# A change to a kernel

A Trainium2 kernel in raw Bass. Each change is traced through the code before it is run; then its result is given, and at the end why.

## The inputs

From the reference program:

~~~python
D_MODEL = 1024
BATCH = 1
SEQ = 256
DEPTH = 2
CHUNK = 64
NORM_EPS = 1e-6
ROPE_BASE = 10000.0
RET_HEADS = 4
RET_DK = 128
RET_DV = 128
RET_QK_W = RET_HEADS * RET_DK
RET_W = RET_HEADS * RET_DV
RET_GN_EPS = 1e-5
RWKV_HEAD = 64
RWKV_HEADS = 8
RWKV_W = RWKV_HEADS * RWKV_HEAD
RWKV_DECAY_LORA = 64
RWKV_AAA_LORA = 64
RWKV_GATE_LORA = 160
RWKV_GN_EPS = 64e-5
RWKV_SPLITS = (RWKV_W, 2 * RWKV_W, 3 * RWKV_W, 3 * RWKV_W + RWKV_DECAY_LORA, 3 * RWKV_W + RWKV_DECAY_LORA + RWKV_AAA_LORA)
RWKV_COLS = 3 * RWKV_W + RWKV_DECAY_LORA + RWKV_AAA_LORA + RWKV_GATE_LORA
MLA_HEADS = 8
MLA_Q_LORA = 256
MLA_KV_LORA = 128
MLA_NOPE = 64
MLA_ROPE = 32
MLA_V = 64
MLA_W = MLA_HEADS * MLA_V
Q_BLOCK = 128
N_BRANCH = 3
BRANCH_W = 512
IN_SIZES = (RET_QK_W, RET_QK_W, RET_W, RET_W, RWKV_COLS, MLA_Q_LORA, MLA_KV_LORA + MLA_ROPE, N_BRANCH * D_MODEL)
IN_SPLITS = tuple(np.cumsum(IN_SIZES)[:-1].tolist())
IN_COLS = sum(IN_SIZES)
D_FF = 2816
N_EXPERTS = 8
TOP_K = 2
~~~

The reference program's inputs, by name, type and shape:

~~~text
x: float32 [1, 256, 1024]
positions: int32 [1, 256]
attn_norm: float32 [2, 1024]
w_in: float32 [2, 1024, 7360]
rwkv_mu: float32 [2, 1824]
rwkv_w0: float32 [2, 512]
rwkv_w2: float32 [2, 64, 512]
rwkv_a0: float32 [2, 512]
rwkv_a2: float32 [2, 64, 512]
rwkv_g2: float32 [2, 160, 512]
rwkv_k_k: float32 [2, 512]
rwkv_k_a: float32 [2, 512]
rwkv_r_k: float32 [2, 8, 64]
rwkv_lnx_w: float32 [2, 512]
mla_q_norm: float32 [2, 256]
mla_w_qb: float32 [2, 256, 768]
mla_kv_norm: float32 [2, 128]
mla_w_kvb: float32 [2, 128, 1024]
w_branch: float32 [2, 3, 512, 1024]
w_o: float32 [2, 1024, 1024]
ffn_norm: float32 [2, 1024]
ffn_w_gate: float32 [1, 1024, 2816]
ffn_w_up: float32 [1, 1024, 2816]
ffn_w_down: float32 [1, 2816, 1024]
moe_router: float32 [1, 1024, 8]
moe_w_gate: float32 [1, 8, 1024, 3584]
moe_w_up: float32 [1, 8, 1024, 3584]
moe_w_down: float32 [1, 8, 3584, 1024]
final_norm: float32 [1024]
~~~

## The kernel

This version passes the check below. Parts that the changes do not touch are left out, as marked.

~~~python
import numpy as np
import concourse.bass as bass
from concourse import mybir
F32 = mybir.dt.float32
I32 = mybir.dt.int32
ALU = mybir.AluOpType
ACT = mybir.ActivationFunctionType
AX = mybir.AxisListType
P = 128
SEQ, D, DEPTH, CHUNK = 256, 1024, 2, 64
T = SEQ // P
KD = D // P
RH, RW = 4, 512
NH, HD, W = 8, 64, 512
LORA = 288
# ... lines 16 to 19 left out
DECAY = float(np.exp(-0.5))
EPS = 1e-6
RING = 3
BANKS = 8
# ... lines 24 to 31 left out
C_RET, C_RWKV, C_MLA, C_GATE = 0, 2048, 2048 + RWCOLS, 2048 + RWCOLS + MLAC
def constants():
    i = np.arange(P)
    same = (i[:, None] // CHUNK) == (i[None, :] // CHUNK)
    s, t = i[:, None], i[None, :]
    c = {"ident": np.eye(P)}
    c["ones"] = np.ones((P, P))
    c["upto"] = (s <= t)
    c["chunk_upto"] = (s <= t) & same
    c["chunk_sel"] = np.stack([i < CHUNK, i >= CHUNK], 1)
    sc, tc = s % CHUNK, np.arange(CHUNK)[None, :]
    strict, incl = sc < tc, sc <= tc
    c["pair_mask"] = np.concatenate([-1.0 * strict, incl, -1.0 * strict, incl], 1)
    b = DIAG
    lv = []
    while b < CHUNK:
        lv.append((sc // (2 * b) == tc // (2 * b)) & ((sc // b) % 2 == 1) & ((tc // b) % 2 == 0))
        b *= 2
    c["levels"] = np.concatenate([x.astype(np.float64) for x in lv], 1)
    c["same_block"] = (s // DIAG == t // DIAG)
    c["chunk_block"] = (sc // DIAG == tc // DIAG)
    c["in_block"] = (i[:, None] % DIAG == np.arange(DIAG)[None, :])
    c["block_parity"] = np.stack([i // DIAG % 2 == 0, i // DIAG % 2 == 1], 1)
    g = np.arange(SEQ)
    lg = np.log(1.0 - 2.0 ** (-5.0 - np.arange(RH)))
    ret = []
    for h in range(RH):
        m = np.exp(lg[h] * np.abs(g[None, :] - i[:, None])) * 128 ** -0.5
        ret.append(m * (i[:, None] // CHUNK <= g[None, :] // CHUNK))
    c["ret_mask"] = np.concatenate(ret, 1)
    c["mla_mask"] = np.where(i[None, :] // CHUNK <= i[:, None] // CHUNK, 0.0, -1e30)
    c["slots"] = np.tile(np.arange(P, dtype=np.float64), (P, 1))
    f32 = np.float32
    inv = [f32(1.0) / (f32(10000.0) ** (np.arange(0, d, 2, dtype=f32) / f32(d))) for d in (128, ROPE)]
    c["inv_freq"] = np.tile(np.concatenate(inv), (P, 1))
    c["experts"] = np.tile(np.arange(NE, dtype=np.float64), (P, 1))
    c["earlier"] = np.tile((np.arange(NE)[None, :] < np.arange(NE)[:, None]).reshape(1, -1), (P, 1))
    out, at = {}, 0
    for k, v in c.items():
        v = v.astype(np.float32)
        out[k] = (at, v.shape[1])
        at += v.shape[1]
    return out, np.ascontiguousarray(np.concatenate([v.astype(np.float32) for v in c.values()], 1))
CONST_AT, CONST = constants()
LEVELS = int(np.log2(CHUNK // DIAG))
VECTORS = ["mu", "w0", "a0", "k_k", "k_a", "r_k", "lnx"]
VEC_AT = {"mu": (0, RWCOLS)}
# ... lines 79 to 84 stand in the diff
TWO_PI += [_c2, float(np.float32(_left - _c2))]
ROUND = 1.5 * 2 ** 23
BRANCHES = (0, 2, 1)
def panels():
    out = []
    for l in range(DEPTH):
# ... lines 91 to 100 left out
IN_PANELS = [(C_RWKV + 1536, LORA), (C_RWKV, 512), (C_RWKV + 512, 512), (C_RWKV + 1024, 512),
             (0, 512), (512, 512), (1024, 512), (1536, 512), (C_MLA, MLAC)]
FFN_COLS = [512] * 5 + [256]
# ... lines 104 to 163 left out
JOB_AT = {n: i for i, (n, _) in enumerate(JOBS)}
def place_jobs():
    bank_of, before, last = {}, {}, {b: -1 for b in range(BANKS)}
    for k, (name, _) in enumerate(JOBS):
# ... lines 168 to 176 left out
BANK_OF, BEFORE = place_jobs()
ITEM = moe_jobs()
ITEM_AT = {n: i for i, (n, _) in enumerate(ITEM)}
PANELS = panels()
# ... lines 181 to 188 left out
class Own:
# ... lines 190 to 192 left out
    def step(self, ins, sem=None):
        sem = sem or self.step_sem
        self.count[id(sem)] = self.count.get(id(sem), 0) + 1
        ins.then_inc(sem, 1)
        self.last = (sem, self.count[id(sem)])
# ... lines 198 to 203 left out
class Signals:
    def __init__(self, nc):
        new = nc.alloc_semaphore
        self.ident_loaded = new("ident_loaded")
        self.const_loaded = new("const_loaded")
# ... lines 209 to 215 stand in the diff
        self.i_hi_ready = new("i_hi_ready")
        self.i_lo_ready = new("i_lo_ready")
        self.i_half_used = new("i_half_used")
        self.i_x_hi_ready = new("i_x_hi_ready")
        self.i_x_lo_ready = new("i_x_lo_ready")
# ... lines 221 to 283 left out
        self.y_pairs_done = new("y_pairs_done")
        self.route_exp = new("route_exp")
        self.route_diff = new("route_diff")
        self.mask_ready = new("mask_ready")
        self.items_ready = new("items_ready")
# ... lines 289 to 296 stand in the diff
        size = -(-int(np.prod(shape[1:])) * 4 // 32) * 32
        if where is None:
            where = at[0]
            at[0] += size
        return nc.alloc_sbuf_tensor_at(name, shape, dt, offset=where)
    h = sb("h", [P, T, D])
    hnT_at = at[0]
    hnT = sb("hnT", [P, KD, SEQ])
    hn_at = at[0]
    hn = sb("hn", [P, T, D])
    y_ret = sb("y_ret", [P, T, W], where=hn_at)
    y_mla = sb("y_mla", [P, T, W], where=hn_at + 4096)
    ring_at = at[0]
# ... lines 310 to 317 stand in the diff
    pos_f = sb("pos_f", [P, T])
    stat = sb("stat", [P, 8, 16])
    den = sb("den", [P, NH, T])
    smax = sb("smax", [P, NH, T])
    decay_end = sb("decay_end", [P, T, 4, 2])
    router = sb("router", [P, KD, NE])
    E = at[0]
    vec = sb("vec", [P, VEC_COLS])
    pr_at = at[0]
    pr = sb("pr", [P, T, RWCOLS])
    scratch = at[0]
# ... lines 329 to 333 left out
    ec_at = at[0]
# ... lines 335 to 339 left out
    B = at[0]
# ... lines 341 to 343 left out
    ix_hi = sb("ix_hi", [P, KD, SEQ], F32R, where=ec_at - 4096)
    ix_lo = sb("ix_lo", [P, KD, SEQ], F32R, where=ec_at + 4096)
# ... lines 346 to 348 left out
    mkT = [sb(f"mkT{g}", [P, 4, SEQ], where=w) for g, w in enumerate((B + 8192, B + 24576))]
# ... lines 350 to 371 left out
    merged = sb("merged", [P, T, D], where=B)
    sigs = [sb(f"sig{n}", [P, 2, T, 512], where=w) for n, w in enumerate((E, E + 8192, ec_at))]
# ... lines 374 to 377 left out
    gT_hi = sb("gT_hi", [P, KD, SEQ], F32R, where=B + 16384)
    gT_lo = sb("gT_lo", [P, KD, SEQ], F32R, where=B + 8192)
    gT = sb("gT", [P, KD, SEQ], where=hnT_at)
    k_hi = [sb(f"k_hi{n}", [P, QUARTER], F32R, where=w) for n, w in enumerate(
        (B + 24576, B + 28672, B + 32768, B + 36864, B + 40960, scratch + 8192, B + 53248, ec_at - 4096))]
    gx_hi = sb("gx_hi", [P, KD, SEQ], F32R, where=B + 16384)
    gx_lo = sb("gx_lo", [P, KD, SEQ], F32R, where=hnT_at)
    g_hi = [sb(f"g_hi{n}", [P, QUARTER], F32R, where=w) for n, w in enumerate(
# ... lines 386 to 390 left out
    fxT = sb("fxT", [P, KD, SEQ], where=B + 45056)
    f_hi = sb("f_hi", [P, 4, HALF], F32R, where=pr_at)
    fx_hi = sb("fx_hi", [P, KD, SEQ], F32R, where=hnT_at)
    fx_lo = sb("fx_lo", [P, KD, SEQ], F32R, where=ec_at)
# ... lines 395 to 397 left out
    xg_hi = sb("xg_hi", [P, KD, P], F32R, where=X + 49152)
    xg_lo = sb("xg_lo", [P, KD, P], F32R, where=X + 53248)
# ... lines 400 to 406 left out
    ey_hi = sb("ey_hi", [P, D], F32R, where=X + 97280)
    ey_lo = sb("ey_lo", [P, D], F32R, where=X + 108544)
# ... lines 409 to 415 left out
    fin = sb("fin", [P, T, D], where=X)
    fgain = sb("fgain", [P, D], where=X + 104448)
# ... lines 418 to 429 left out
    banks = [nc.alloc_psum_tensor(f"bank{i}", [P, 512], F32) for i in range(BANKS)]
    s = Signals(nc)
    x_loaded = [nc.alloc_semaphore(f"x{t}_loaded") for t in range(T)]
    slot_loaded = [nc.alloc_semaphore(f"slot{i}_loaded") for i in range(RING)]
# ... lines 434 to 438 left out
    NPAN = len(PANELS)
    def product(eng, job):
        eng.wait_ge(s.product_ready, JOB_AT[job] + 1)
        return banks[BANK_OF[job]]
# ... lines 443 to 445 left out
    def used_up(n):
        kind, l, j, _ = PANELS[n]
        if kind == "ffn_down" and j < 5:
            return s.f_half_used, 12 + 2 * (j + 1)
        job = {"in": f"in{j}_1.{l}", "ffn_gate": f"fg{j}1.0", "ffn_up": f"fu{j}1.0", "ffn_down": "fd11.0",
               "lora": f"g1.{l}", "mla": f"mk11.{l}", "gate": f"gt{2 * j + 1}.{l}",
               "branch": f"br{j}11.{l}", "o": f"o{j}1.{l}"}[kind]
        return s.product_ready, JOB_AT[job] + 1
    FIRST_FFN = next(m for m, p in enumerate(PANELS) if p[0] == "ffn_gate")
    def ffn_half(q, ring=ring):
        width = FFN_COLS[q // 4] * 4 if q < 24 else FFN_COLS[(q - 24) // 2] // P * D // 2
        return ring[:, (FIRST_FFN + q // 2) % RING, width * (q % 2):width * (q % 2) + width], width
    NIN = 2 * len(IN_PANELS)
    def in_half(l, q, ring=ring):
        width = IN_PANELS[q // 2][1] * KD // 2
        return ring[:, (PANELS.index(("in", l, q // 2, 1))) % RING, width * (q % 2):width * (q % 2) + width], width
# ... lines 462 to 471 left out
    def g_quarter(l, n, ring=ring):
        return ring[:, PANELS.index(("gate", l, n // 4, 1)) % RING, QUARTER * (n % 4):QUARTER * (n % 4) + QUARTER]
# ... lines 474 to 478 left out
    def g_panel_loaded(eng, l, n):
        if n % 4 == 0:
            m = PANELS.index(("gate", l, n // 4, 1))
            eng.wait_ge(slot_loaded[m % RING], panel_loaded(m))
    def k_quarter(l, n, ring=ring):
        m = PANELS.index((("branch", l, 1, 1), ("o", l, 1, 1))[n // 4])
        return ring[:, m % RING, QUARTER * (n % 4):QUARTER * (n % 4) + QUARTER], m
    def ahead(eng, job):
        eng.wait_ge(s.product_ready, len(JOBS) + AHEAD - (len(ITEM) - 1 - ITEM_AT[job]))
        return banks[ITEM_AT[job] % BANKS]
    def half_used(q, item):
        before, q = (1, q + 2 * EP) if q < 0 else (0, q)
# ... lines 491 to 495 left out
    def panel_loaded(n):
        return 16 * sum(PANELS[m][3] for m in range(n + 1) if m % RING == n % RING)
    def rows(w):
        return w.rearrange("(p c) n -> p c n", p=P)
# ... lines 500 to 503 left out
    @block.sync
    def _(sp):
        sp.dma_start(cst[:, 0:P], const[:, 0:P]).then_inc(s.ident_loaded, 16)
        sp.dma_start(h[:, 0, :], x[0, 0:P, :]).then_inc(x_loaded[0], 16)
# ... lines 508 to 515 stand in the diff
                sp.wait_ge(*used_up(n - RING))
            slot = ring[:, n % RING, :]
            sem = slot_loaded[n % RING]
            def cols(w, c0, width):
# ... lines 520 to 526 stand in the diff
            elif kind == "lora":
                sp.dma_start(slot[0:64, 0:512], rwkv_w2[l]).then_inc(sem, 16)
                sp.dma_start(slot[64:128, 0:512], rwkv_a2[l]).then_inc(sem, 16)
                sp.dma_start(slot[:, 512:1024], rwkv_g2[l, 0:128, :]).then_inc(sem, 16)
                sp.dma_start(slot[0:32, 1024:1536], rwkv_g2[l, 128:160, :]).then_inc(sem, 16)
            elif kind == "mla":
                sp.dma_start(slot[:, 0:1536].rearrange("p (c n) -> p c n", c=2), rows(mla_w_qb[l])).then_inc(sem, 16)
                sp.dma_start(slot[:, 1536:2560], mla_w_kvb[l]).then_inc(sem, 16)
            elif kind == "branch":
                cols(w_branch[l, j], 0, D)
            elif kind == "o":
                cols(w_o[l], 512 * j, 512)
            elif kind == "ffn_gate":
                cols(ffn_w_gate[0], 512 * j, FFN_COLS[j])
            elif kind == "ffn_up":
                cols(ffn_w_up[0], 512 * j, FFN_COLS[j])
            else:
                cols(ffn_w_down[0, 512 * j:512 * j + FFN_COLS[j], :], 0, D)
        def expert_panels(e, item):
            for m in range(EP):
                i = (NPAN + m) % RING
                if m < RING:
                    sp.wait_ge(*used_up(NPAN - RING + m))
                sp.wait_ge(s.lo_ready, item * (2 * EP) + (2 * RING + 2 * (m - RING + 1)))
                if m < 14:
                    w = (moe_w_gate, moe_w_up)[m % 2][0, bass.ds(e, 1), :, 512 * (m // 2):512 * (m // 2) + 512]
                    k, order = KD, "o (c p) n -> p (o c) n"
                else:
                    w = moe_w_down[0, bass.ds(e, 1), 512 * (m - 14):512 * (m - 14) + 512, :]
                    k, order = 4, "o (p c) n -> p (o c) n"
                sp.dma_start(ring[:, i, :].rearrange("p (c n) -> p c n", c=k),
                             w.rearrange(order, p=P)).then_inc(slot_loaded[i], 16)
        with sp.Fori(0, SURE) as item:
            expert_panels(item, item)
        sp.wait_ge(s.items_ready, 1)
        n_items = sp.value_load(items[0:1, 24:25], min_val=SURE, max_val=SURE + 3)
        with sp.If(n_items > SURE):
            with sp.Fori(SURE, n_items) as item:
                e = sp.value_load(items[0:1, bass.ds(item + 12, 1)], min_val=0, max_val=NE - 1)
                expert_panels(e, item)
            sp.nop()
        with sp.Else():
            sp.nop()
        sp.wait_ge(s.lo_ready, n_items * (2 * EP) + (2 * RING + 2 * (1 - RING)))
        sp.dma_start(ring[:, NPAN % RING, :].rearrange("p (c n) -> p c n", c=KD),
                     moe_w_gate[0, 0, :, 0:512].rearrange("(c p) n -> p c n", p=P)).then_inc(slot_loaded[NPAN % RING], 16)
        for t in range(T):
            sp.wait_ge(s.fin_ready, t + 1)
            sp.dma_start(out[0, t * P:(t + 1) * P, :], fin[:, t, :]).then_inc(s.out_stored, 16)
        sp.wait_ge(s.out_stored, 16 * T)
    @block.gpsimd
    def _(pool):
        for t in range(T):
            pool.dma_start(pos_i[:, t:t + 1], positions[:, t * P:(t + 1) * P].rearrange("a p -> p a"))\
                .then_inc(s.pos_loaded, 16)
        pool.dma_start(router[:], moe_router[0].rearrange("(c p) n -> p c n", p=P)).then_inc(s.router_loaded, 16)
# ... lines 583 to 593 left out
        for l in range(DEPTH):
            if l:
                pool.wait_ge(s.merged_done, 2 * T * l)
            for name, w in (("mu", rwkv_mu[l]), ("w0", rwkv_w0[l]), ("a0", rwkv_a0[l]), ("k_k", rwkv_k_k[l]),
                            ("k_a", rwkv_k_a[l]), ("r_k", rwkv_r_k[l].rearrange("h d -> (h d)")),
                            ("lnx", rwkv_lnx_w[l])):
# ... lines 600 to 639 left out
        pool.dma_start(fgain[:], final_norm.partition_broadcast(P)).then_inc(s.fgain_loaded, 16)
    @block.scalar
    def _(act):
# ... lines 643 to 650 left out
            act.wait_ge(s.var_ready, T * m + t + 1)
            own.step(A.activation(factor(m, t), factor(m, t), ACT.Sqrt), s.root_ready)
        def copy_out(job, dst, cols=None, rows_=P, scale=1.0):
            b = product(act, job)
            src = b[0:rows_, 0:cols or 512]
# ... lines 656 to 677 stand in the diff
                elif l and q < 2:
                    act.wait_ge(s.f_half_used, 18 + 4 * q)
                own.step(A.activation(i_hi[:, (q + 1) % 4, 0:width], src, ACT.Copy), s.i_hi_ready)
            if l:
                in_hi(0)
                in_hi(1)
            for t in range(T):
# ... lines 685 to 687 left out
                for u in range(2):
                    four, tok = slice(4 * u, 4 * u + 4), slice(t * P, (t + 1) * P)
# ... lines 690 to 697 left out
            for j, (c0, width) in enumerate(IN_PANELS):
# ... lines 699 to 703 left out
                for t in range(T):
                    if j < 4:
                        o = 1536 if j == 0 else 512 * (j - 1)
                        dst = pr[:, t, o:o + width]
                    elif j < 8:
# ... lines 709 to 711 left out
                    copy_out(f"in{j}_{t}.{l}", dst, width, scale=factor(2 * l, t))
# ... lines 713 to 716 left out
                if j < 4:
# ... lines 718 to 720 left out
                    act.dma_start(prev[16:P, :, o:o + width], pr[15:P - 1, :, o:o + width])\
                        .then_inc(shift_loaded[j], 16)
                    act.dma_start(prev[1:16, :, o:o + width], pr[0:15, :, o:o + width])\
                        .then_inc(shift_loaded[j], 16)
                    act.dma_start(prev[0:1, 1, o:o + width], pr[P - 1:P, 0, o:o + width])\
# ... lines 726 to 746 left out
            copy_out(f"g0.{l}", gg[:, 0, :])
            own.step(A.activation(gx_hi[:], hnT[:], ACT.Copy), s.gx_hi_ready)
            copy_out(f"g1.{l}", gg[:, 1, :])
            for t in range(T):
# ... lines 751 to 757 stand in the diff
                    ins = A.activation(cT[:, i, t * P:(t + 1) * P], b[:, i * P:(i + 1) * P], ACT.Copy,
                                       scale=mgain[:, l, i:i + 1])
                    own.step(ins) if i < 2 else own.free(ins, f"cT{t}.{l}")
            read_out(act, f"z1.{l}")
# ... lines 762 to 821 left out
            def gn_root(m, c0):
                act.wait_ge(s.gn_var_ready, 3 * l + m + 1)
                own.step(A.activation(stat[:, 4, c0:c0 + 8], stat[:, 4, c0:c0 + 8], ACT.Sqrt), s.gn_root_ready)
            def turned_tile(t):
                b, tok = product(act, f"yT1{t}.{l}"), slice(t * P, (t + 1) * P)
# ... lines 827 to 835 left out
            def merged_high(t):
                own.settle()
                for u in range(2):
                    part = slice(4 * u, 4 * u + 4), slice(t * P, (t + 1) * P)
                    own.step(A.activation(gT_hi[:, part[0], part[1]], gT[:, part[0], part[1]], ACT.Copy),
# ... lines 841 to 895 left out
            def ffn_high(q):
                src, width = ffn_half(q)
# ... lines 898 to 902 left out
                own.step(A.activation(f_hi[:, q % 4, 0:width], src, ACT.Copy), s.f_hi_ready)
# ... lines 904 to 952 left out
        def gathered_hi(eng_wait):
            for u in range(2):
                b = eng_wait(f"gx{u}")
                for i in range(4):
                    ins = A.activation(xg_hi[:, 4 * u + i, :], b[:, i * P:(i + 1) * P], ACT.Copy,
                                       scale=gains[:, 1, 1, 4 * u + i:4 * u + i + 1])
# ... lines 959 to 966 left out
        with act.Fori(0, n_items) as item:
            def item_product(job, back=0):
                act.wait_ge(s.product_ready, item * len(ITEM) + (len(JOBS) + AHEAD + ITEM_AT[job] + 1 - back))
                return banks[ITEM_AT[job] % BANKS]
            def hi(q):
                if q % 2 == 0:
                    m = q // 2
                    i = (NPAN + m) % RING
                    before = 16 * sum(PANELS[n][3] for n in range(NPAN) if n % RING == i)
# ... lines 976 to 1002 left out
        def last_product(job):
            act.wait_ge(s.product_ready, n_items * len(ITEM) + (len(JOBS) + AHEAD + ITEM_AT[job] + 1 - len(ITEM)))
            return banks[ITEM_AT[job] % BANKS]
# ... lines 1006 to 1012 left out
    def _(pe):
# ... lines 1014 to 1016 left out
        def bank(job):
            k = BEFORE[job]
            if k >= 0:
                e = JOBS[k][1]
                pe.wait_ge(freed[e], freed_count(k, e))
            return banks[BANK_OF[job]]
        def panel(kind):
            n = used[0]
            assert PANELS[n][0] == kind, (n, PANELS[n], kind)
# ... lines 1026 to 1028 left out
        def panel_of(kind, l, j):
            n = PANELS.index((kind, l, j, 1))
# ... lines 1031 to 1035 left out
        def transpose_rows(job, src, t, u, blocks=False):
            b = bank(job)
            for i in range(4):
                n = 4 * u + i
                cols = slice(n * P, n * P + P) if blocks else slice(n, D, KD)
                ins = TR(b[:, i * P:(i + 1) * P], src[:, t, cols], ident)
# ... lines 1042 to 1047 left out
        def project(job, lhs, slot, k, width, t, c0=0, row=None):
            b = bank(job)
            w = slot[:, 0:k * (row or width)].rearrange("p (c n) -> p c n", c=k)
            for c in range(k):
                ins = M(b[:, 0:width], lhs[:, c, t * P:(t + 1) * P], w[:, c, c0:c0 + width], start=c == 0,
                        stop=c == k - 1)
            done(ins)
        def three(dst, x, hi, lo, c, t, cols, start, stop):
            tok = slice(t * P, (t + 1) * P)
            for n, (a, v) in enumerate(((x[0], hi), (x[0], lo), (x[1], hi))):
                ins = M(dst, a[:, c, tok], v[:, cols], start=start and n == 0, stop=stop and n == 2,
                        skip_group_check=True)
            return ins
        def keep_on(dst, n):
# ... lines 1062 to 1068 stand in the diff
                    read_out(pe, f"fd1{t}.{l - 1}")
                else:
# ... lines 1071 to 1076 stand in the diff
                    for t in range(T):
                        b = bank(f"loT{t}.{l}")
                        TR(b[:, 0:128], pr[:, t, 1536:1664], ident)
                        TR(b[:, 128:256], pr[:, t, 1664:1792], ident)
                        done(TR(b[0:32, 256:384], pr[:, t, 1792:1824], ident))
# ... lines 1082 to 1085 left out
                for r, t in order:
# ... lines 1087 to 1091 left out
                    for c in range(4):
                        ins = three(bs[t][:, 0:width], (ix_hi, ix_lo), i_hi[:, (q + 1) % 4, :], lo, 4 * r + c, t,
                                    slice(width * c, width * c + width), r + c == 0, r == 1 and c == 3)
                    if r:
                        done(ins)
                    elif t == T - 1:
                        ins.then_inc(s.i_half_used, 1)
            slot = panel("lora")
            for t in range(T):
                read_out(pe, f"loT{t}.{l}")
                done(M(bank(f"z{t}.{l}")[:], loT[0:64, t, 0:128], slot[0:64, 0:512], start=True, stop=True))
                done(M(bank(f"a{t}.{l}")[:], loT[64:128, t, 0:128], slot[64:128, 0:512], start=True, stop=True))
                b = bank(f"g{t}.{l}")
                M(b[:], loT[:, t, 128:256], slot[:, 512:1024], start=True, stop=False)
                done(M(b[:], loT[0:32, t, 256:384], slot[0:32, 1024:1536], start=False, stop=True))
# ... lines 1107 to 1124 left out
            slot = panel("mla")
            read_out(pe, f"cT1.{l}")
            for t in range(T):
                for u in range(2):
                    project(f"mq{t}{u}.{l}", cT, slot, 2, 384, t, 384 * u, 768)
            read_out(pe, f"sR3.{l}")
            for t in range(T):
                b = bank(f"oR{t}.{l}")
                for i in range(RH):
                    o = b[:, i * P:(i + 1) * P]
                    cols = slice(i * P, (i + 1) * P)
                    if t == 0:
                        ins = M(o, sR[:, i, 0:128], raw[:, 2, 0, cols], start=True, stop=True)
                    else:
                        M(o, sR[:, i, 128:256], raw[:, 2, 0, cols], start=True, stop=False)
                        ins = M(o, sR[:, i, 256:384], raw[:, 2, 1, cols], start=False, stop=True)
                done(ins)
            for t in range(T):
                for u in range(2):
                    done(M(bank(f"mk{t}{u}.{l}")[:], cT[:, 2, t * P:(t + 1) * P],
                           slot[:, 1536 + 512 * u:2048 + 512 * u], start=True, stop=True))
# ... lines 1146 to 1156 left out
            def gate_units(a, b_):
                for m in range(a, b_):
# ... lines 1159 to 1167 left out
                    dst = banks[BANK_OF[f"gt{n // 4 * 2 + t}.{l}"]]
                    ins = three(dst[:], (gx_hi, gx_lo), g_hi[G_PLACE[n]], g_quarter(l, n, ring_lo), x, t,
                                slice(512 * c, 512 * c + 512), x == 0, x == KD - 1)
                    if x == KD - 1:
                        done(ins)
                    elif r == 3:
# ... lines 1174 to 1177 left out
            for q, src in enumerate((mq, mk)):
# ... lines 1179 to 1190 left out
            def turn_mixer_inputs(t):
                for hp in range(4):
                    b = bank(f"kT{t}{hp}.{l}")
                    for i, (src, c0) in enumerate(scan_in):
                        ins = TR(b[:, i * P:(i + 1) * P], src[:, t, c0 + hp * P:c0 + (hp + 1) * P], ident)
# ... lines 1196 to 1240 left out
            def branch_slot(n):
                slot = panel_of("branch", l, n)
# ... lines 1243 to 1566 left out
        keep_on(banks[ITEM_AT["gx0"] % BANKS], 4)
        pe.wait_ge(s.hn_ready, T)
        pe.wait_ge(s.sel_ready, 1)
        gather(lambda job: banks[ITEM_AT[job] % BANKS])
        for u in range(2):
            done(M(banks[ITEM_AT[f"ed{u}"] % BANKS][:], ident, cst[:, 0:512], start=True, stop=True))
        pe.wait_ge(s.items_ready, 1)
        n_items = pe.value_load(items[0:1, 24:25], min_val=SURE, max_val=SURE + 3)
        def scatter(item, b_of):
            for u in range(2):
                pe.wait_ge(s.freed_vec, item * IF["vec"] + (LOOP_FR["vec"] - 1 + u))
                for t in range(T):
                    b = b_of(f"sc{u}{t}")
                    for i, part in enumerate((ey_hi, ey_lo)):
                        ins = M(b[:], selT[:, t * P:(t + 1) * P], part[:, 512 * u:512 * u + 512], start=i == 0,
                                stop=i == 1)
                    done(ins)
        with pe.Fori(0, n_items) as item:
# ... lines 1585 to 1592 left out
            def item_bank(job):
# ... lines 1594 to 1600 left out
                return banks[k % BANKS]
            def three(dst, x_hi, x_lo, b, k, start, stop):
                pairs = ((x_hi, w_hi[:, b, k]), (x_hi, w_lo[:, b, k]), (x_lo, w_hi[:, b, k]))
                for n, (a, w) in enumerate(pairs):
# ... lines 1605 to 1615 left out
            for j in range(7):
                for g, name in enumerate(("eg", "eu")):
                    b = item_bank(f"{name}{j}")
                    for r in range(2):
# ... lines 1620 to 1623 left out
                        for c in range(4):
                            x = 4 * r + c
                            ins = three(b[:], xg_hi[:, x, :], xg_lo[:, x, :], q % PARTS,
                                        slice(512 * c, 512 * c + 512), x == 0, x == KD - 1)
# ... lines 1628 to 1639 left out
            for j in range(7):
# ... lines 1641 to 1643 left out
                for r in range(2):
                    q = 28 + 2 * j + r
                    half(q)
                    for u, b in enumerate((b0, b1)):
                        for c in range(2):
                            x = 4 * j + 2 * r + c
                            ins = three(b[:], ehT_hi[:, x, :], ehT_lo[:, x, :], q % PARTS,
                                        slice(D * c + 512 * u, D * c + 512 * u + 512), x == 0, x == 27)
# ... lines 1652 to 1658 left out
        scatter(n_items, lambda job: banks[ITEM_AT[job] % BANKS])
    @block.vector
    def _(dve):
# ... lines 1662 to 1666 left out
        def norm_variance(m, t):
            dve.wait_ge(s.sumsq_ready, T * m + t + 1)
            step(V.tensor_scalar(factor(m, t), factor(m, t), 1.0 / D, EPS, ALU.mult, ALU.add), s.var_ready)
# ... lines 1670 to 1672 left out
        def transposed(name, l, g, t, u, dst):
            b = product(dve, f"{name}{t}{u}.{l}")
            free(tt(dst[:, 4 * u:4 * u + 4, t * P:(t + 1) * P], b[:].rearrange("p (c n) -> p c n", c=4),
                    wide(gains[:, l, g, 4 * u:4 * u + 4], P), ALU.mult), f"{name}{t}{u}.{l}")
# ... lines 1677 to 1680 left out
        def group_variance(y, squares, c0, width, eps):
            mean, var = stat[:, 3, c0:c0 + 8], stat[:, 4, c0:c0 + 8]
            v = y.rearrange("p t (g e) -> p (t g) e", e=width)
            sq = squares.rearrange("p t (g e) -> p (t g) e", e=width)
            step(V.reduce_sum(mean, v, AX.X))
            settle()
            step(V.tensor_scalar(mean, mean, 1.0 / width, None, ALU.mult))
            settle()
            step(tt(v, v, wide(mean, width), ALU.subtract))
# ... lines 1690 to 1694 left out
            step(V.tensor_scalar(var, var, 1.0 / width, eps, ALU.mult, ALU.add), s.gn_var_ready)
        def group_scale(y, c0, width, m):
            var = stat[:, 4, c0:c0 + 8]
            v = y.rearrange("p t (g e) -> p (t g) e", e=width)
            dve.wait_ge(s.gn_root_ready, m + 1)
            step(V.reciprocal(var, var))
            settle()
            step(tt(v, v, wide(var, width), ALU.mult))
# ... lines 1703 to 1709 stand in the diff
                lo, _ = in_half(l, q, ring_lo)
                step(tt(lo, src, i_hi[:, (q + 1) % 4, 0:width].bitcast(F32), ALU.subtract), s.i_lo_ready)
            def ix_low(t, u):
                four, tok = slice(4 * u, 4 * u + 4), slice(t * P, (t + 1) * P)
                dve.wait_ge(s.i_x_hi_ready, 2 * T * l + 2 * t + u + 1)
# ... lines 1715 to 1743 left out
            if l == 0:
# ... lines 1745 to 1751 left out
                step(V.tensor_scalar(cosT[:], sinT[:], 1.0 / (2 * np.pi), ROUND, ALU.mult, ALU.add))
# ... lines 1753 to 1755 left out
                for part in TWO_PI:
                    step(V.scalar_tensor_tensor(out=sinT[:], in0=cosT[:], scalar=-part, in1=sinT[:], op0=ALU.mult,
                                                op1=ALU.add))
                    settle()
                half_pi, pi = float(np.float32(np.pi / 2)), 3.1415925
                turn = rope_tmp[:, 0:160].rearrange("p (t n) -> p t n", t=T)
                step(V.tensor_scalar(turn, sinT[:], half_pi, -2 * np.pi, ALU.is_gt, ALU.mult))
# ... lines 1763 to 1767 left out
            for j, (a, b_) in enumerate(((1536, RWCOLS), (0, 512), (512, 1024), (1024, 1536))):
# ... lines 1769 to 1844 left out
            for t in range(T):
                b = banks[BANK_OF[f"cum{t}.{l}"]]
# ... lines 1847 to 1911 left out
            def merged_low(t):
                dve.wait_ge(s.k_x_hi_ready, 4 * l + 2 * t + 2)
                for u in range(2):
                    part = slice(4 * u, 4 * u + 4), slice(t * P, (t + 1) * P)
                    step(tt(gT_lo[:, part[0], part[1]], gT[:, part[0], part[1]],
                            gT_hi[:, part[0], part[1]].bitcast(F32), ALU.subtract), s.m_lo_ready)
            def finish_tile(t):
                one = slice(t, t + 1)
# ... lines 1920 to 1928 left out
            for t in range(T):
# ... lines 1930 to 1936 left out
                for c0 in range(0, P, 2 * DIAG):
                    q = slice(c0, c0 + 2 * DIAG)
                    step(V.tensor_copy(pairs32[q, :, :], m1[q, :, c0 % CHUNK:c0 % CHUNK + 2 * DIAG]))
# ... lines 1940 to 1946 left out
                for g in range(2):
                    four = slice(4 * g, 4 * g + 4)
# ... lines 1949 to 1962 left out
                for g in range(2):
                    four = slice(4 * g, 4 * g + 4)
# ... lines 1965 to 1972 left out
                for lv in range(LEVELS):
                    for g in range(2):
                        four = slice(4 * g, 4 * g + 4)
# ... lines 1976 to 1978 left out
                    for g in range(2):
                        four = slice(4 * g, 4 * g + 4)
# ... lines 1981 to 1994 left out
                for n in (2 * t, 2 * t + 1):
                    o = slice(64 * (n % 2), 64 * (n % 2) + 64)
# ... lines 1997 to 2037 left out
            def ffn_low(q):
                src, width = ffn_half(q)
                dve.wait_ge(s.f_hi_ready, q + 1)
                lo, _ = ffn_half(q, ring_lo)
                step(tt(lo, src, f_hi[:, q % 4, 0:width].bitcast(F32), ALU.subtract), s.f_lo_ready)
# ... lines 2043 to 2045 left out
            if l == DEPTH - 1:
                V.tensor_copy(smax[:, 1, :], smax[:, 0, :]).then_inc(s.lo_ready, 2 * RING)
            fx = fxT if l == 0 else hnT
            def fx_low(t, u):
                four, tok = slice(4 * u, 4 * u + 4), slice(t * P, (t + 1) * P)
                dve.wait_ge(s.f_x_hi_ready, 2 * t + u + 1)
# ... lines 2052 to 2058 stand in the diff
            add_to_h(f"o01.{l}", 1, 0)
            for u in range(2):
                transposed("fT", l, 1, 0, u, fx)
            for u in range(2 if l == 0 else 0):
                fx_low(0, u)
# ... lines 2064 to 2074 left out
            if l == 0:
                for q in range(2, 36):
# ... lines 2077 to 2089 left out
                    if q % 4 == 2 and 10 <= q <= 30:
                        j = (q - 10) // 4
                        k = FFN_COLS[j] // P
                        for t in range(T):
                            b = product(dve, f"hT{j}{t}.0")
                            dve.wait_ge(s.f_x_hi_ready, 4 + T * j + t + 1)
                            tok = slice(t * P, (t + 1) * P)
# ... lines 2097 to 2186 left out
        def gathered_lo(bank_of, n):
            for u in range(2):
                b = bank_of(f"gx{u}")
                dve.wait_ge(s.x_hi_ready, n + (u + 1))
                for i in range(4):
                    c = 4 * u + i
                    ins = V.scalar_tensor_tensor(out=xg_lo[:, c, :], in0=b[:, i * P:(i + 1) * P],
                                                 scalar=gains[:, 1, 1, c:c + 1], in1=xg_hi[:, c, :].bitcast(F32),
                                                 op0=ALU.mult, op1=ALU.subtract)
                ins.then_inc(s.freed_vec, 1)
        def down_out(bank_of, n):
            for u in range(2):
                cols = slice(512 * u, 512 * u + 512)
                b = bank_of(f"ed{u}")
                dve.wait_ge(s.ey_hi_ready, n + (u + 1))
                tt(ey_lo[:, cols], b[:], ey_hi[:, cols].bitcast(F32), ALU.subtract).then_inc(s.freed_vec, 1)
# ... lines 2203 to 2210 left out
        with dve.Fori(0, n_items) as item:
            next_column = dve.value_load(items[0:1, bass.ds(item + 1, 1)], min_val=0, max_val=NE * T + NE - 1)
            def item_product(job):
                dve.wait_ge(s.product_ready, item * len(ITEM) + (len(JOBS) + AHEAD + ITEM_AT[job] + 1))
                return banks[ITEM_AT[job] % BANKS]
            def before(job):
                dve.wait_ge(s.product_ready,
                            item * len(ITEM) + (len(JOBS) + AHEAD - len(ITEM) + ITEM_AT[job] + 1))
                return banks[ITEM_AT[job] % BANKS]
# ... lines 2220 to 2251 left out
        def final(job):
# ... lines 2253 to 2256 left out
            return banks[ITEM_AT[job] % BANKS]
# ... lines 2258 to 2261 left out
        for t in range(T):
            norm_variance(4, t)
            norm_factor(4, t)
            dve.wait_ge(s.freed_vec, n_items * IF["vec"] + (LOOP_FR["vec"] + 3 + t))
            settle()
# ... lines 2267 to 2285 stand in the diff
    args.append(nc.dram_tensor("const_dram", CONST.shape, F32, kind="ExternalInput").ap())
    args.append(nc.dram_tensor("out_dram", (1, SEQ, D), F32, kind="ExternalOutput").ap())
    build(nc, *args)
    r = run_bass_kernel_spmd(nc, [arrays], core_ids=[0])
    return r.results[0]["out_dram"]
~~~

## The check

Each version is built for the chip and then run in the instruction-level simulator with its race detector on. The run must end, and the outputs must be finite and agree with the reference within bounds. A version can fail by a data race, a semaphore race, a deadlock, NaN or inf, wrong values, a read of memory that it has not written, or a refusal by the build. The simulator fills memory that was never written with NaN and refuses most reads of bytes that still belong to an earlier tile.

## Change 1, to the kernel above

~~~diff
--- before.py
+++ after.py
@@ -79,6 +79,7 @@
 for _n, _v in enumerate(VECTORS[1:]):
     VEC_AT[_v] = (RWCOLS + _n * W, W)
 VEC_COLS = RWCOLS + 6 * W
+GAIN_COLS = DEPTH * (2 * KD + 3)
 TWO_PI = [6.28125]
 _left = 2 * np.pi - TWO_PI[0]
 _c2 = float(np.round(_left * 2 ** 20) / 2 ** 20)
@@ -209,7 +210,7 @@
         self.pos_loaded = new("pos_loaded")
         self.mu_loaded = new("mu_loaded")
         self.vec_loaded = new("vec_loaded")
-        self.first_gain_loaded = new("first_gain_loaded")
+        self.early_loaded = new("early_loaded")
         self.gain_loaded = new("gain_loaded")
         self.router_loaded = new("router_loaded")
         self.fgain_loaded = new("fgain_loaded")
@@ -289,8 +290,8 @@
         self.sel_ready = new("sel_ready")
         self.ey_hi_ready = new("ey_hi_ready")
         self.fin_ready = new("fin_ready")
-def build(nc, x, positions, attn_norm, w_in, rwkv_mu, rwkv_w0, rwkv_w2, rwkv_a0, rwkv_a2, rwkv_g2, rwkv_k_k,
-          rwkv_k_a, rwkv_r_k, rwkv_lnx_w, mla_q_norm, mla_w_qb, mla_kv_norm, mla_w_kvb, w_branch, w_o, ffn_norm,
+def build(nc, x, positions, all_gains, w_in, rwkv_mu, rwkv_w0, rwkv_w2, rwkv_a0, rwkv_a2, rwkv_g2, rwkv_k_k,
+          rwkv_k_a, rwkv_r_k, rwkv_lnx_w, mla_w_qb, mla_w_kvb, w_branch, w_o,
           ffn_w_gate, ffn_w_up, ffn_w_down, moe_router, moe_w_gate, moe_w_up, moe_w_down, final_norm, const, out):
     at = [-(-int(nc.sbuf_base) // 64) * 64]
     def sb(name, shape, dt=F32, where=None):
@@ -310,8 +311,10 @@
     ring = sb("ring", [P, RING, SLOT])
     ring_lo = sb("ring_lo", [P, RING, SLOT], F32R, where=ring_at)
     cst = sb("cst", [P, CONST.shape[1]])
-    gains = sb("gains", [P, DEPTH, 2, KD])
-    mgain = sb("mgain", [P, DEPTH, 3])
+    gains_at = at[0]
+    gain_cols = sb("gain_cols", [P, GAIN_COLS])
+    gains = sb("gains", [P, DEPTH, 2, KD], where=gains_at)
+    mgain = sb("mgain", [P, DEPTH, 3], where=gains_at + DEPTH * 2 * KD * 4)
     cosT = sb("cosT", [P, T, 80])
     sinT = sb("sinT", [P, T, 80])
     pos_i = sb("pos_i", [P, T], I32)
@@ -508,8 +511,6 @@
         for n, (kind, l, j, _) in enumerate(PANELS):
             if n == 1:
                 sp.dma_start(h[:, 1, :], x[0, P:2 * P, :]).then_inc(x_loaded[1], 16)
-                for t in range(T):
-                    sp.wait_ge(x_loaded[t], 16)
             if n == 2:
                 sp.dma_start(cst[:, P:], const[:, P:]).then_inc(s.const_loaded, 16)
             if n >= RING:
@@ -520,7 +521,12 @@
                 k = w.shape[0] // P
                 dst = slot[:, 0:k * width].rearrange("p (c n) -> p c n", c=k)
                 sp.dma_start(dst, rows(w)[:, :, c0:c0 + width]).then_inc(sem, 16)
-            if kind == "in":
+            if n == 1:
+                c0, width = IN_PANELS[j]
+                for part, loaded in ((slice(0, 4), s.early_loaded), (slice(4, KD), sem)):
+                    sp.dma_start(slot[:, part.start * width:part.stop * width].rearrange("p (c n) -> p c n", c=4),
+                                 rows(w_in[l])[:, part, c0:c0 + width]).then_inc(loaded, 16)
+            elif kind == "in":
                 cols(w_in[l], *IN_PANELS[j])
             elif kind == "gate":
                 cols(w_in[l], C_GATE + D * BRANCHES[j // 2] + 512 * (j % 2), 512)
@@ -656,22 +662,18 @@
             if len(dst.shape) == 3:
                 src = src.rearrange("p (a b) -> p a b", a=dst.shape[1])
             own.free(A.activation(dst, src, ACT.Copy, scale=scale), job)
-        act.dma_start(gains[:, 0, 0, :], attn_norm[0].rearrange("(p c) -> p c", p=P)).then_inc(s.first_gain_loaded, 16)
-        for l in range(DEPTH):
-            for g, w in enumerate((attn_norm, ffn_norm)):
-                if l + g:
-                    act.dma_start(gains[:, l, g, :], w[l].rearrange("(p c) -> p c", p=P)).then_inc(s.gain_loaded, 16)
-            act.dma_start(mgain[:, l, 0:2], mla_q_norm[l].rearrange("(p c) -> p c", p=P)).then_inc(s.gain_loaded, 16)
-            act.dma_start(mgain[:, l, 2:3], mla_kv_norm[l].rearrange("(p c) -> p c", p=P)).then_inc(s.gain_loaded, 16)
+        act.dma_start(gain_cols[:], all_gains).then_inc(s.gain_loaded, 16)
         act.wait_ge(s.ident_loaded, 16)
         own.step(A.activation(den[:, 0, 0:1], C("ident", 0, 1), ACT.Copy))
         for l in range(DEPTH):
             if l:
-                act.wait_ge(s.gain_loaded, 16 * (4 * DEPTH - 1))
+                act.wait_ge(s.gain_loaded, 16)
             def in_hi(q):
                 src, width = in_half(l, q)
-                if q % 2 == 0:
-                    n = PANELS.index(("in", l, q // 2, 1))
+                n = PANELS.index(("in", l, q // 2, 1))
+                if q % 2 == 0 and n == 1:
+                    act.wait_ge(s.early_loaded, 16)
+                elif q % 2 == 0 or n == 1:
                     act.wait_ge(slot_loaded[n % RING], panel_loaded(n))
                 if q > 3:
                     in_half_used(act, l, q - 4)
@@ -751,7 +753,7 @@
                 for q in range(2):
                     copy_out(f"rT{q}{t}.{l}", qkT[:, q, :, t, :])
             if l == 0:
-                act.wait_ge(s.gain_loaded, 16 * (4 * DEPTH - 1))
+                act.wait_ge(s.gain_loaded, 16)
             for t in range(T):
                 b = product(act, f"cT{t}.{l}")
                 for i in range(3):
@@ -1062,7 +1064,7 @@
             for _ in range(n):
                 M(dst[:, 0:128], ident, ident, start=True, stop=True)
         pe.wait_ge(s.ident_loaded, 16)
-        keep_on(bank("nT00.0"), 14)
+        keep_on(bank("nT00.0"), 5)
         for l in range(DEPTH):
             for t in range(T):
                 if l:
@@ -1071,6 +1073,8 @@
                     pe.wait_ge(x_loaded[t], 16)
                 for u in range(2):
                     transpose_rows(f"nT{t}{u}.{l}", h, t, u)
+                if l == 0:
+                    keep_on(banks[BANK_OF["in0_0.0"]], (8, 2)[t])
             for j, (_, width) in enumerate(IN_PANELS):
                 if j == 8:
                     pe.wait_ge(s.lora_act_ready, l + 1)
@@ -1703,7 +1707,7 @@
             settle()
         for l in range(DEPTH):
             if l == 0:
-                dve.wait_ge(s.first_gain_loaded, 16)
+                dve.wait_ge(s.gain_loaded, 16)
             def in_lo(q):
                 src, width = in_half(l, q)
                 dve.wait_ge(s.i_hi_ready, NIN * l + q + 1)
@@ -2052,7 +2056,7 @@
                 step(tt(fx_lo[:, four, tok], fxT[:, four, tok], fx_hi[:, four, tok].bitcast(F32), ALU.subtract),
                      s.f_x_lo_ready)
             if l == 0:
-                dve.wait_ge(s.gain_loaded, 16 * (4 * DEPTH - 1))
+                dve.wait_ge(s.gain_loaded, 16)
             add_to_h(f"o00.{l}", 0, 0)
             merged_low(1)
             add_to_h(f"o10.{l}", 0, 1)
@@ -2267,19 +2271,27 @@
             own.step(V.scalar_tensor_tensor(out=fin[:, t, :], in0=h[:, t, :], scalar=factor(4, t), in1=fgain[:],
                                             op0=ALU.mult, op1=ALU.mult), s.fin_ready)
     blk.__exit__(None, None, None)
-_INS = ["x", "positions", "attn_norm", "w_in", "rwkv_mu", "rwkv_w0", "rwkv_w2", "rwkv_a0", "rwkv_a2", "rwkv_g2",
-        "rwkv_k_k", "rwkv_k_a", "rwkv_r_k", "rwkv_lnx_w", "mla_q_norm", "mla_w_qb", "mla_kv_norm", "mla_w_kvb",
-        "w_branch", "w_o", "ffn_norm", "ffn_w_gate", "ffn_w_up", "ffn_w_down", "moe_router", "moe_w_gate",
-        "moe_w_up", "moe_w_down", "final_norm"]
+_INS = ["x", "positions", "gains", "w_in", "rwkv_mu", "rwkv_w0", "rwkv_w2", "rwkv_a0", "rwkv_a2", "rwkv_g2",
+        "rwkv_k_k", "rwkv_k_a", "rwkv_r_k", "rwkv_lnx_w", "mla_w_qb", "mla_w_kvb", "w_branch", "w_o",
+        "ffn_w_gate", "ffn_w_up", "ffn_w_down", "moe_router", "moe_w_gate", "moe_w_up", "moe_w_down", "final_norm"]
+def gain_columns(attn_norm, ffn_norm, mla_q_norm, mla_kv_norm):
+    cols = []
+    for l in range(DEPTH):
+        cols.append(attn_norm[l].reshape(P, KD))
+        cols.append(ffn_norm[l].reshape(P, KD) if l == 0 else ffn_norm[l].reshape(KD, P).T)
+    for l in range(DEPTH):
+        cols += [mla_q_norm[l].reshape(P, 2), mla_kv_norm[l].reshape(P, 1)]
+    return np.ascontiguousarray(np.concatenate(cols, 1))
 def kernel(**inputs):
     import concourse.bacc as bacc
     from concourse.bass_utils import run_bass_kernel_spmd
     nc = bacc.Bacc("TRN2", target_bir_lowering=False, num_devices=1)
     arrays, args = {}, []
     for name in _INS:
-        a = np.ascontiguousarray(inputs[name])
-        if name == "ffn_norm":
-            a = np.ascontiguousarray(np.stack([a[0], a[1].reshape(KD, P).T.reshape(D)]))
+        if name == "gains":
+            a = gain_columns(*(np.asarray(inputs[n]) for n in ("attn_norm", "ffn_norm", "mla_q_norm", "mla_kv_norm")))
+        else:
+            a = np.ascontiguousarray(inputs[name])
         arrays[f"{name}_dram"] = a
         args.append(nc.dram_tensor(f"{name}_dram", a.shape, mybir.dt.from_np(a.dtype), kind="ExternalInput").ap())
     arrays["const_dram"] = CONST
~~~

### Trace

1. Hunks in order.
- `GAIN_COLS = DEPTH * (2 * KD + 3)` is a new width.
- `first_gain_loaded` becomes `early_loaded`.
- `build` takes `all_gains` instead of four norm tensors.
- `gain_cols` is allocated, with `gains` and `mgain` as aliases.
- SP loses its two `x_loaded` waits.
- SP loads panel 1 as two DMAs, on `early_loaded` and `slot_loaded[1]`.
- ACT has one gain DMA in place of seven small ones plus the first, and its waits change to 16.
- `in_hi` has a new wait rule.
- PE `keep_on` goes from 14 to 5, and gains 8 and 2 on the bank of `in0_0.0`.
- DVE waits change to `gain_loaded` 16.
- The host packs the columns in `gain_columns`.

2. Layout of the gains. `GAIN_COLS` = 2 * (16 + 3) = 38 columns, 152 bytes, rounded by `sb` to 160. Previously `gains` took 32 * 4 = 128 and `mgain` 24 rounded to 32, also 160, so every later offset stays. `gains` covers columns 0..31. `mgain` sits at `gains_at + DEPTH * 2 * KD * 4` = +128, columns 32..37. The DMA writes 0..37, so both aliases are fully written and neither advances `at[0]`.

3. Does the host pack in that order? The first loop appends attn[0], ffn[0], attn[1], ffn[1], 8 columns each. This is index l*16 + g*8 + c, the layout of `[P, DEPTH, 2, KD]`. The second appends q (2) and kv (1) per layer, index 32 + 3l + i, matching `mgain[:, l, 0:2]` and `2:3`. `attn_norm[l].reshape(P, KD)` is the old `"(p c) -> p c"`. For ffn of layer 1 the old path was `reshape(KD, P).T.reshape(D)` followed by p-major reading, which gives back `reshape(KD, P).T`, as now. q is 256 = 128*2 and kv is 128*1. The values are the same.

4. Argument order. `_INS` reads x, positions, gains, w_in, mu, w0, w2, a0, a2, g2, k_k, k_a, r_k, lnx_w, w_qb, w_kvb, w_branch, w_o, the three ffn weights, router, the three moe weights, final_norm. The new signature lists the same sequence, then `const, out`, which are appended last. The DRAM name `gains_dram` does not collide with SBUF `gains`. The DRAM shape [128, 38] equals `gain_cols[:]`.

5. Semaphore `gain_loaded`. One DMA adds 16, and all printed waits ask for 16: ACT at the cT point for l = 0 and at l = 1, DVE at the top of l = 0 and before `add_to_h`. Only the full 16 means landed by the Trainium skill's DMA page, and there is just one contributor, so no mixture of increments can meet the wait. Is any gain read before a wait? DVE's `transposed` reads `gains[:, 0, 0, ..]` after its opening wait. ACT reads `mgain` in cT after `act.wait_ge(s.gain_loaded, 16)`. ACT's input-high code at lines 690 to 697 is left out. The deleted name `first_gain_loaded` had a wait only on DVE in the diff, so a direct ACT read there would have had no wait of its own before either. A leftover wait for 112 in an omitted line would hang, but none is shown.

6. Removed SP waits. Which accesses did they order? They preceded panel 1's DMA, the `const_loaded` DMA and later loads. Panel 1 and the constants write the ring and `cst`, not `h`, so the destinations are disjoint from h. PE has its own `pe.wait_ge(x_loaded[t], 16)` before transposing. ACT reads h for the sum of squares in omitted lines 690 to 697. In layer 0 those reads come after ACT's `read_out` of the nT jobs, which descend from PE's own `x_loaded` waits, so they do not need the SP waits. DVE's writes to h follow products descended from PE's waits. The semaphores still reach 16 for their own waiters.

7. Panel 1 halves. At n == 1, assuming the entry is ("in", 0, 1, 1) (lines 91 to 100 are left out, though `IN_PANELS[j]` needs it), c0 = 2048 and width = 512. Part 0:4 writes slot elements 0..2047, part 4:8 writes 2048..4095. Each view is c=4 by 512 and the source `rows(w_in[l])[:, part, ..]` is [128, 4, 512]. `in_half` gives width 512*8/2 = 2048, halves at 0 and 2048: exact match. `slot_loaded[1]` gets 16 from the second DMA only; `panel_loaded(1)` = 16 * 1. Panel 4 later makes the total what it was.

8. Trace `in_hi`.
- q = 0: n = 0, waits `slot_loaded[0]` at 16. q = 1: no wait, as before.
- q = 2: n = 1, waits `early_loaded` 16, then reads elements 0..2047.
- q = 3: n = 1, the `elif` waits `slot_loaded[1]` at 16, then reads the rest.
- q = 4: n = 2, even, normal wait. q = 17: odd, n = 8, none.
- Layer 1: n is far above 1, so the old rule applies.

Could the second half be announced while the first is in flight? Two DMAs may finish in either order, but q = 2 has already waited on its own semaphore.

9. In-place low half. `in_lo(2)` writes `ring_lo` over elements 0..2047 after `i_hi_ready` 3, while the second DMA may still be filling 2048..4095. Is that overlap a race? The byte ranges are disjoint, 8192 bytes each. `in_lo(3)` waits `i_hi_ready` 4, which follows ACT's `slot_loaded[1]` wait. Slot 1's refill at n = 4 waits `used_up(1)`, the product `in1_1.0`, which descends from both halves. So neither DMA can collide with the refill, and the later increments of `slot_loaded[1]` come after q = 3's wait was met.

10. PE fillers. `keep_on(banks[BANK_OF["in0_0.0"]], 8)` writes columns 0:128 with start and stop both true, without passing through `bank`. Is anyone reading that bank? In layer 0 only nT00 and nT01 have been issued by then, and nT10 and nT11 too by the 2 fillers of t = 1. Eight banks start with `last` = -1. The selection lines 168 to 176 are left out, so distinctness of the fifth bank is not printed; an oldest-bank choice would give an untouched bank. If it were an nT bank, DVE's read of it would clash with the fill. `ident` has been waited on.

11. Does the filler spoil in0_0? The first real matmul has `start=start and n == 0` at r + c == 0. By the Trainium skill's PSUM page such a matmul clears the bank's bits on the quadrants written and overwrites; all 128 output partitions are written, so filler sums are discarded. TensorE matmuls complete in program order, so fill then product on one bank is ordered. The fillers carry no increment, leaving `product_ready` counts alone. For t = 1 the 2 fillers again precede any `in` product. The initial 5 go to nT00's bank ahead of its transposes, as 14 did.

12. Weighing. Byte layout, values, argument order and half boundaries all agree. What remains open is unseen: bank placement, and leftover uses of the old counts. The riskiest new access is ACT's read of panel 1's first half, closed by `act.wait_ge(s.early_loaded, 16)`; next is the unguarded filler into in0_0's bank, closed by start on the first product and by a fifth bank of eight. The forecast is that the version passes.

Verdict before the run: it passes the check (chance of passing: 90 in 100).

### Result

The version read memory that it had not written, or went out of bounds.

~~~text
RuntimeError: Attempt to read data for sbuf tensor gains_58 (id: 15) accessed memory that's potentially conflicting with
  - gain_cols_57 (line 302, 
~~~

## Trying a fix

The message says that a read through `gains_58` touched memory that potentially conflicts with `gain_cols_57`, and it is cut after `line 302, `, in the entry for `gain_cols_57`. The change allocates `gain_cols`, then places separate tensors `gains` and `mgain` over its bytes. ACT's single DMA writes columns 0 to 37 through `gain_cols`. Nothing writes through `gains`, so its first reader, likely DVE's `transposed`, reads bytes that belong to another tensor. Waiting on `gain_loaded` orders the read but does not change ownership. The line `gains = sb(..., where=gains_at)` set it off. `mgain` has the same slip, reached later by the cT activations. A repair can give DMA and readers one tensor. Making both names views of `gain_cols` does so and keeps the single DMA; separate tensors would need separate loads.

~~~diff
--- before.py
+++ after.py
@@ -312,8 +312,7 @@
     ring_lo = sb("ring_lo", [P, RING, SLOT], F32R, where=ring_at)
     cst = sb("cst", [P, CONST.shape[1]])
-    gains_at = at[0]
     gain_cols = sb("gain_cols", [P, GAIN_COLS])
-    gains = sb("gains", [P, DEPTH, 2, KD], where=gains_at)
-    mgain = sb("mgain", [P, DEPTH, 3], where=gains_at + DEPTH * 2 * KD * 4)
+    gains = gain_cols[:, 0:DEPTH * 2 * KD].rearrange("p (l g c) -> p l g c", l=DEPTH, g=2)
+    mgain = gain_cols[:, DEPTH * 2 * KD:GAIN_COLS].rearrange("p (l c) -> p l c", l=DEPTH)
     cosT = sb("cosT", [P, T, 80])
     sinT = sb("sinT", [P, T, 80])
~~~

Both views address the tensor that the DMA writes: columns 0 to 31 as l, g, c and 32 to 37 as l and c, the order packed by `gain_columns`. The allocation stays 160 bytes, so no offset or count moves. The new risk is an omitted use that needs a tensor rather than a view. A hidden second fault could lie in the fillers on the bank of `in0_0.0` or an omitted wait. Both look less likely than a pass. Chance of passing: 88 in 100.

The patched version passed the check.

The run confirms the cause: with both names as views of `gain_cols`, the same check passes. It does not show that a chip would have gone wrong before, since neither version was run on a chip. Addresses, DMA, waits and instructions are unchanged, so the patch only quiets the check; it gives up nothing of the change. No other place to mend shows in the printed code.

## Why change 1 failed

The deciding rule is stated by the check's own text: most reads of bytes that still belong to an earlier tile are refused. Before the change, `gains` and `mgain` had bytes of their own and the old DMAs wrote them by name. By the code, the wait for the DMA's full 16 orders the data before the read, and an engine sees only addresses, so only the checker objects.

The trace in hindsight. Step 2 went wrong: "The DMA writes 0..37, so both aliases are fully written". It counted bytes and never asked under which name they were written. Steps 3 and 5 then checked values and semaphores on that footing, and step 12 did not list the alias among the risks. The diff shows one DMA, into `gain_cols`, with the old DMAs into `gains` and `mgain` deleted. By contrast `gT_hi`, also placed by offset, is written under the name later read, and `in_lo` writes `ring_lo` under its own name.

Step 10 noted that the filler's bank is not printed and offered an oldest-bank choice only as a condition; step 12 then called the risk closed "by a fifth bank of eight", which the printed code does not show. The patched version keeps that filler unchanged and passes.

To carry over. When a change places a separate allocation over bytes of another tensor, as here where several loads are merged into one and the old names are kept at the same offset, check for each name read that the last write of those bytes went through that name, or that the name is a view of the written tensor.
